# A change to a kernel

A Trainium2 kernel in raw Bass. Each change is traced through the code before it is run; then its result is given, and at the end why.

## The inputs

From the reference program:

~~~python
D_MODEL = 1024
BATCH = 1
SEQ = 512
DEPTH = 1
DA_HEADS = 8
DA_HEAD_DIM = 64
DA_V_DIM = 2 * DA_HEAD_DIM
DA_QK = DA_HEADS * 2 * DA_HEAD_DIM
DA_WIDTH = DA_HEADS * DA_V_DIM
DN_HEADS = 8
DN_KEY_DIM = 128
DN_VAL_DIM = 128
DN_QK = DN_HEADS * DN_KEY_DIM
DN_WIDTH = DN_HEADS * DN_VAL_DIM
DN_CONV = 4
DN_CHUNK = 64
MEM_LEN = 256
CA_HEADS = 4
CA_HEAD_DIM = 256
CA_WIDTH = CA_HEADS * CA_HEAD_DIM
N_BRANCH = 3
BRANCH_WIDTH = 1024
D_FF = 4 * D_MODEL
REL_BUCKETS = 32
REL_MAX_EXACT = 16
REL_MAX_DIST = 128
Q_BLOCK = 128
EPS = 1e-6
IN_SPLITS = (DA_QK, DA_QK, DA_WIDTH,
             DN_QK, DN_QK, DN_WIDTH, DN_WIDTH,
             DN_HEADS, DN_HEADS,
             CA_WIDTH,
             N_BRANCH * D_MODEL)
IN_WIDTH = sum(IN_SPLITS)
SPLIT_IDX = tuple(int(i) for i in np.cumsum(IN_SPLITS)[:-1])
kernel_name = "hybrid_diffattn_gdn_memxattn_gated_merge"
_drawn_inputs = setup_inputs
def setup_inputs(seed: int = 0) -> dict:
    key = jax.random.key(seed)
    ks = jax.random.split(key, 24)
    nrm = jax.random.normal
    f32 = jnp.float32
    return {
        "x": nrm(ks[0], (BATCH, SEQ, D_MODEL), f32),
        "mem": nrm(ks[1], (BATCH, MEM_LEN, D_MODEL), f32),
        "rel_bias": 0.5 * nrm(ks[2], (REL_BUCKETS, DA_HEADS), f32),
        "w_in": nrm(ks[3], (DEPTH, D_MODEL, IN_WIDTH), f32) * D_MODEL ** -0.5,
        "conv_w": nrm(ks[4], (DEPTH, DN_CONV, 2 * DN_QK + DN_WIDTH), f32) * DN_CONV ** -0.5,
        "dn_a_log": jnp.log(jax.random.uniform(ks[5], (DEPTH, DN_HEADS), f32, 1.0, 16.0)),
        "dn_dt_bias": 0.1 * nrm(ks[6], (DEPTH, DN_HEADS), f32),
        "dn_norm_g": 1.0 + 0.1 * nrm(ks[7], (DEPTH, DN_VAL_DIM), f32),
        "da_lambda": 0.1 * nrm(ks[8], (DEPTH, 4, DA_HEAD_DIM), f32),
        "da_subln_g": 1.0 + 0.1 * nrm(ks[9], (DEPTH, DA_V_DIM), f32),
        "mem_norm_g": 1.0 + 0.1 * nrm(ks[10], (DEPTH, D_MODEL), f32),
        "w_mem_kv": nrm(ks[11], (DEPTH, D_MODEL, 2 * CA_WIDTH), f32) * D_MODEL ** -0.5,
        "w_branch": nrm(ks[12], (DEPTH, N_BRANCH, BRANCH_WIDTH, D_MODEL), f32) * BRANCH_WIDTH ** -0.5,
        "w_out": nrm(ks[13], (DEPTH, D_MODEL, D_MODEL), f32) * D_MODEL ** -0.5,
        "ln_mix_pre": 1.0 + 0.1 * nrm(ks[14], (DEPTH, D_MODEL), f32),
        "ln_mix_post": 1.0 + 0.1 * nrm(ks[15], (DEPTH, D_MODEL), f32),
        "ln_ff_pre": 1.0 + 0.1 * nrm(ks[16], (DEPTH, D_MODEL), f32),
        "ln_ff_post": 1.0 + 0.1 * nrm(ks[17], (DEPTH, D_MODEL), f32),
        "w_ff1": nrm(ks[18], (DEPTH, D_MODEL, D_FF), f32) * D_MODEL ** -0.5,
        "w_ff2": nrm(ks[19], (DEPTH, D_FF, D_MODEL), f32) * D_FF ** -0.5,
    }
def setup_inputs(seed=0):
    import zlib
    import numpy as np
    out = dict(_drawn_inputs(seed))
    spreads = {}
    factors = {'dn_dt_bias': 36.675,
     'mem_norm_g': 4.746,
     'dn_a_log': 3.177,
     'dn_norm_g': 4.55,
     'da_subln_g': 2.768}
    for name, (base, spread) in spreads.items():
        noise = np.random.default_rng([zlib.crc32(name.encode()), seed]).standard_normal(out[name].shape)
        drawn = base * np.exp(spread * noise) if base else spread * noise
        out[name] = __import__('jax').numpy.asarray(drawn.astype(out[name].dtype))
    for name, factor in factors.items():
        out[name] = (out[name] * factor).astype(out[name].dtype)
    return out
~~~

## The kernel

This version passes the check below. Parts that the changes do not touch are left out, as marked.

~~~python
import math
from contextlib import ExitStack
import numpy as np
import concourse.bass as bass
from concourse import mybir
F32 = mybir.dt.float32
F32R = mybir.dt.float32r
I32 = mybir.dt.int32
ALU = mybir.AluOpType
ACT = mybir.ActivationFunctionType
AX_X = mybir.AxisListType.X
P = 128
D = 1024
S = 512
KT = D // P
ST = S // P
MEM = 256
MT = MEM // P
DFF = 4 * D
HA, DA = 8, 64
HB = 8
HC = 4
EPS = 1e-6
LAM_INIT = 0.8 - 0.6 * math.exp(-0.3 * 0)
BUCKETS, MAX_EXACT, MAX_DIST = 32, 16, 128
SPAN = 3 * P
NEG = -1e30
NM = 7
COL = {"aq": 0, "ak": D, "av": 2 * D, "dq": 3 * D, "dk": 4 * D, "dv": 5 * D, "dz": 6 * D,
       "ba": 7 * D, "cq": 7 * D + 2 * HB, "gate": 8 * D + 2 * HB}
RAW, SPL = 3, 3
C_ID, C_UPTO, C_AFTER, C_MASK0, C_CAUS = 0, 1, 2, 3, 3 + NM
NCONST = 4 + NM
PC_PRE, PC_MEM, PC_FF = 0, 8, 16
PC_SUB, PC_DNG = 24, 25
PC_CONV = 26
PC_ALOG = PC_CONV + 96
PC_DTB = PC_ALOG + HB
PC_LAM = PC_DTB + HB
NPAR = PC_LAM + 4 * DA
PARTS = {"mv": "A", "cs": "AD", "ct": "A", "cv": "A", "av": "A", "as0": "A", "as1": "AD", "at": "A",
         "ap": "AD", "ay": "A",
# ... lines 43 to 49 stand in the diff
        out += [("cs", h), ("ct", h), ("cv", h)]
    for h in range(HA):
        out += [("av", h), ("as0", h), ("as1", h), ("at", h), ("ap", h), ("ay", h)]
    return out
def delta_steps():
    out = []
    for p in range(HB // 2):
# ... lines 57 to 62 left out
        for c in range(ST):
            if c:
                out.append(("sa", p, c))
            out.append(("sb", p, c))
        out.append(("dO", p, 0))
# ... lines 68 to 83 stand in the diff
    evac = {}
    need_free = {}
    for p in range(1, HB // 2):
        for k in ("dq", "dk", "dv"):
# ... lines 88 to 97 left out
    need_tile[("mv", 0)] = need_tile[("mv", 1)] = ("mv", KT - 1)
    for h in range(HC):
        need_tile[("cs", h)] = ("cq", 2 * h + 1)
# ... lines 101 to 103 left out
        need_tile[("dq", p, 0)] = ("dv", 2 * p + 1)
        need_tile[("dO", p, 0)] = ("dz", 2 * p + 1)
# ... lines 106 to 109 left out
    now = []
    half = 0
    slot = 0
    while todo or gates or now or ai < len(attn) or di < len(delta) or finish.get(slot):
        if not now:
            if todo and all(need_free.get(t) is None or need_free[t] in done for t in todo[0][:1]):
                now = list(todo.pop(0))
            elif gates:
# ... lines 118 to 125 stand in the diff
                evac[t] = slot
# ... lines 127 to 133 stand in the diff
            if t is None or evac.get(t, slot + 9) < slot:
                sa = ai
                done[attn[ai]] = slot
                a_next = slot + COVER.get(attn[ai][0], 1)
                ai += 1
        if di < len(delta) and slot >= d_next:
            t = need_tile.get(delta[di])
            if t is None or evac.get(t, slot + 9) < slot:
                sd = di
# ... lines 143 to 149 left out
    tiles, slots, need_free = plan_mixing()
    n_mix = len(tiles)
    tiles = list(tiles)
# ... lines 153 to 155 left out
    for half in range(2):
# ... lines 157 to 171 left out
def along(ap, n):
    return view(ap, [list(ap.ap[1]), [0, n]])
def over(ap, m):
    return view(ap, [[0, m], list(ap.ap[1])])
def flat(ap3):
    return ap3.rearrange("p a b -> p (a b)")
def build(nc, weights, x, mem, w_ba, params, consts, onehot, relb, post_g, y_dram, gate_dram, f_dram, frep_dram, out):
    TILES, N_MIX, SLOTS, NEED_FREE = plan_tiles()
# ... lines 180 to 187 left out
    conv_tiles = [t for t in range(N_MIX) if TILES[t][0] in ("dq", "dk", "dv")]
# ... lines 189 to 193 left out
    SC_A = DA ** -0.5
    SC_C = (D // HC) ** -0.5
    with ExitStack() as ctx:
        def sem(name):
            return ctx.enter_context(nc.semaphore(name))
        def sb_in(c):
            return lambda name, shape, dt=F32: c.enter_context(nc.sbuf_tensor(name, shape, dt))
        sb = sb_in(ctx)
        acc = ctx.enter_context(nc.psum_tensor("acc", [P, 2, 512], F32))
        ps_a = ctx.enter_context(nc.psum_tensor("ps_a", [P, 3, 512], F32))
        ps_d = ctx.enter_context(nc.psum_tensor("ps_d", [P, 3, 512], F32))
        side = [ps_a, ps_d]
# ... lines 206 to 208 left out
        cst = sb("cst", [P, NCONST, P])
        par = sb("par", [P, NPAR])
        ones = sb("ones", [P, P])
        sml = sb("sml", [P, 160])
        smd = sb("smd", [P, 96])
        ident = cst[:, C_ID, :]
        mix = ExitStack()
        sm = sb_in(mix)
        n_hi = sm("n_hi", [P, KT, S], F32R)
        n_lo = sm("n_lo", [P, KT, S], F32R)
        strip = sm("strip", [P, HA, 2 * P])
        beta = sm("beta", [P, HB, ST])
        hbeta = sm("hbeta", [P, HB, ST])
        gdec = sm("gdec", [P, HB, ST])
# ... lines 223 to 233 left out
        vnew = sm("vnew", [P, 2, P])
        first = ExitStack()
# ... lines 236 to 244 stand in the diff
        sd_ = sb_in(dl)
        names = ["Q", "SCR", "K", "KB", "V", "QT", "QDT", "KTT", "KBT", "ET", "LT", "AT", "TT"]
        B = {n: sd_("d_" + n, [P, 8, P]) for n in names}
        Q, SCR, K, KB, V, QT, QDT, KTT, KBT, ET, LT, AT, TT = (B[n] for n in names)
        XT, TN, Z, U, WT, O = KBT, QT, KTT, Q, SCR, LT
        c1 = ExitStack()
        sc_ = sb_in(c1)
        mk_T = sc_("mk_T", [P, KT, MEM])
# ... lines 253 to 258 stand in the diff
        p_a = sa_("p_a", [P, 2, 10 * P])
        wT = sa_("wT", [P, 10 * P])
# ... lines 261 to 266 left out
        w_ba_sb = s3("w_ba_sb", [P, KT, 2 * HB])
        wb_hi = s3("wb_hi", [P, KT, 2 * HB], F32R)
        wb_lo = s3("wb_lo", [P, KT, 2 * HB], F32R)
# ... lines 270 to 277 left out
        onehot_sb = strip[0:BUCKETS, 0:2, :].rearrange("p a b -> p (a b)")[:, 0:SPAN]
# ... lines 279 to 296 left out
        h1 = sl("h1", [P, ST, D])
# ... lines 298 to 307 left out
        late.close()
        ld = [sem(f"ld{i}") for i in range(RAW)]
        hi_ready = sem("hi_ready")
# ... lines 311 to 318 stand in the diff
        ach = sem("ach")
        pch = sem("pch")
        su_sq = sem("su_sq")
        su_norm = sem("su_norm")
        su_tr = sem("su_tr")
        su_full = sem("su_full")
        su_hi = sem("su_hi")
        su_lo = sem("su_lo")
        ba_split = sem("ba_split")
        ba_mm = sem("ba_mm")
        ba_act = sem("ba_act")
        ba_dve = sem("ba_dve")
        g_ready = sem("g_ready")
        g_mm = sem("g_mm")
        g_exp = sem("g_exp")
        f_mm = sem("f_mm")
        f_sb = sem("f_sb")
# ... lines 336 to 339 left out
        lam_sum = sem("lam_sum")
        lam_exp = sem("lam_exp")
# ... lines 342 to 372 left out
        n2n = sem("n2n")
        tr2 = sem("tr2")
# ... lines 375 to 381 stand in the diff
        hl_ok = sem("hl_ok")
        f_ev = sem("f_ev")
# ... lines 384 to 388 left out
        LAMS, LAME, NLAM = smd[:, 2:4], smd[:, 4:6], smd[:, 6:7]
        relb_sb = sml[0:BUCKETS, 32:32 + HA]
        ealog = sml[:, 64:64 + HB]
        f_row = qkv_T[0:HA, 1, 2, 0:SPAN]
        p_a_scr = flat(conv_o[:, 0])
        lam_prod = z_t[:, 0:2 * DA].rearrange("p (a d) -> p a d", a=2)
# ... lines 395 to 408 stand in the diff
            return {0: q * P, 1: 512 + q * P, 2: 1024 + q * P, 3: 512}[kt]
        def t_pack(kt, q):
# ... lines 411 to 416 left out
            t += k
        L_F1 = [32, 56]
# ... lines 419 to 444 stand in the diff
                    sp.dma_start(f_dram, f_row).then_inc(f_out, 16)
                elif step == 1:
                    sp.wait_ge(f_out, 16)
                    sp.dma_start(frep_dram, bass.AP(tensor=f_dram.tensor, offset=f_dram.offset,
                                                    ap=[[SPAN, HA], [0, P], [1, SPAN]])).then_inc(f_rep, 16)
                elif step == 2:
                    sp.wait_ge(f_rep, 16)
# ... lines 452 to 479 left out
            for r, (tile, t0, k) in enumerate(LATE):
                if r < N_BR:
                    b, m = r // KT, r % KT
                    if r in Y_AT:
                        n = Y_AT[r]
                        if n:
                            sp.wait_ge(yl_ready, KT * n)
                        sp.dma_start(y_raw[:], y_dram[BR[n]]).then_inc(y_in[n], 16)
                    if r >= 3:
                        sp.wait_ge(gated, r - 2)
                    sp.dma_start(g_in[:, r % 3], gate_dram[tile[1]]).then_inc(gin[r % 3], 16)
                if r == N_BR + 2:
# ... lines 492 to 498 stand in the diff
                sp.wait_ge(fin, i + 1)
                sp.dma_start(out[i * P:(i + 1) * P, :], h1[:, i]).then_inc(o_done, 16)
            sp.wait_ge(o_done, 16 * ST)
        @block.gpsimd
        def _(pool):
            def split_lo(t):
                if t < NT:
                    pool.wait_ge(hi_ready, t + 1)
                    if t >= SPL:
                        pool.wait_ge(tile_used, t - SPL + 1)
                    nc.gpsimd.tensor_tensor(w_lo[:, t % SPL], w_raw[:, t % RAW],
                                            w_hi[:, t % SPL].bitcast(F32), ALU.subtract).then_inc(lo_ready, 1)
# ... lines 511 to 527 stand in the diff
                    return
                pool.wait_ge(d_mm, i + 1)
                heads = slice(2 * p, 2 * p + 2)
                if kind == "dv":
                    pool.wait_ge(g_exp, 1)
# ... lines 533 to 561 left out
            for r, (tile, t0, k) in enumerate(LATE):
# ... lines 563 to 572 left out
                if r == N_BR + KT - 1:
                    for i in range(ST):
                        pool.wait_ge(n2h, i + 1)
                        nc.gpsimd.tensor_tensor(n2_lo[:, :, i * P:(i + 1) * P], blocks(tok[:]),
                                                n2_hi[:, :, i * P:(i + 1) * P].bitcast(F32),
                                                ALU.subtract).then_inc(n2l, 1)
                if tile[0] == "f1":
                    f = tile[1]
                    pool.wait_ge(hh_ok, f + 1)
                    nc.gpsimd.tensor_tensor(h_lo[:, f % 16], sq[:, f % 2], h_hi[:, f % 16].bitcast(F32),
# ... lines 583 to 603 stand in the diff
            nc.scalar.activation(LAME, LAMS, ACT.Exp).then_inc(lam_exp, 1)
            act.wait_ge(ba_dve, 1)
            nc.scalar.activation(ba[:, 0], ba[:, 0], ACT.Tanh, scale=0.5)
            nc.scalar.activation(ba[:, 2], ba[:, 2], ACT.Exp)
            nc.scalar.activation(ealog, par[:, PC_ALOG:PC_ALOG + HB], ACT.Exp).then_inc(ba_act, 1)
            def evacuate(t):
                kind, j = TILES[t]
                bank = acc[:, t % 2]
                act.wait_ge(tile_used, t + 1)
# ... lines 613 to 693 left out
            def delta(i):
# ... lines 695 to 705 left out
                else:
                    dst = {"dq": Q, "dk": K, "dqT": QT, "dqd": QDT, "dkT": KTT, "dkb": KBT, "T1": TN, "Tc": TN,
                           "Za": Z, "dU": U, "dW": WT}[kind]
                    last = nc.scalar.copy(flat(dst[:]), two(ps_d))
                last.then_inc(d_act, 1)
            for n, (main, ev, fi, sa, sd) in enumerate(SLOTS):
# ... lines 712 to 718 stand in the diff
                if fi is not None:
                    finish(fi)
                if sa is not None:
                    attn(sa)
                if sd is not None:
# ... lines 724 to 730 left out
            for i in range(ST):
                act.wait_ge(tr1, i + 1)
                nc.scalar.activation(junk[:], two(side[i % 2]), ACT.Square,
                                     accum_out=sml[:, 96 + i:97 + i]).then_inc(ss1, 1)
# ... lines 735 to 751 left out
        def _(dve):
            n_own = [0]
            def link(ins):
                n_own[0] += 1
                ins.then_inc(vch, 1)
                dve.wait_ge(vch, n_own[0])
# ... lines 758 to 765 left out
            def split_hi(t):
                if t < NT:
                    dve.wait_ge(ld[t % RAW], 16 * (t // RAW + 1))
                    if t >= SPL:
# ... lines 770 to 810 stand in the diff
            V_.tensor_tensor(ba[:, 2], ba[:, 2], ba[:, 1], ALU.min).then_inc(ba_dve, 1)
            dve.wait_ge(lam_exp, 1)
            link(V_.tensor_tensor(NLAM, LAME[:, 1:2], LAME[:, 0:1], ALU.subtract))
            link(V_.tensor_scalar(NLAM, NLAM, LAM_INIT, None, ALU.subtract))
            dve.wait_ge(ba_act, 1)
            V_.tensor_scalar(beta[:], ba[:, 0], 0.5, 0.5, ALU.mult, ALU.add)
            V_.tensor_scalar(hbeta[:], ba[:, 0], 0.25, 0.25, ALU.mult, ALU.add)
            link(V_.tensor_scalar(ba[:, 3], ba[:, 2], 2.0, None, ALU.add))
            link(V_.reciprocal(ba[:, 4], ba[:, 3]))
            link(V_.tensor_tensor(ba[:, 4], ba[:, 4], ba[:, 2], ALU.mult))
            link(V_.tensor_tensor(ba[:, 5], ba[:, 4], ba[:, 4], ALU.mult))
            link(V_.tensor_scalar(ba[:, 3], ba[:, 5], 1.0 / 17, None, ALU.mult))
            for n in range(15, 1, -2):
                link(V_.scalar_tensor_tensor(out=ba[:, 3], in0=ba[:, 3], scalar=1.0 / n, in1=ba[:, 5],
                                             op0=ALU.add, op1=ALU.mult))
            link(V_.scalar_tensor_tensor(out=ba[:, 3], in0=ba[:, 3], scalar=1.0, in1=ba[:, 4], op0=ALU.add, op1=ALU.mult))
            link(V_.tensor_scalar(ba[:, 1], ba[:, 1], 0.0, None, ALU.max))
            link(V_.scalar_tensor_tensor(out=ba[:, 1], in0=ba[:, 3], scalar=2.0, in1=ba[:, 1], op0=ALU.mult, op1=ALU.add))
            V_.scalar_tensor_tensor(out=gdec[:], in0=ba[:, 1], scalar=-1.0, in1=along(ealog, ST),
                                    op0=ALU.mult, op1=ALU.mult).then_inc(g_ready, 1)
            def conv(t):
                kind, h = TILES[t]
                n = n_conv[t]
                col = PC_CONV + 4 * ({"dq": 0, "dk": 8, "dv": 16}[kind] + h)
# ... lines 835 to 837 left out
                for j in (1, 2, 3):
                    ins = V_.scalar_tensor_tensor(out=y, in0=conv_x[:, n % 2, j:j + S], scalar=par[:, col + j:col + j + 1],
# ... lines 840 to 850 left out
                    V_.scalar_tensor_tensor(out=conv_o[:, ("dq", "dk", "dv").index(kind), h % 2],
                                            in0=conv_x[:, n % 2, 3:3 + S], scalar=1.0, in1=conv_y[:, n % 2],
                                            op0=ALU.add, op1=ALU.mult).then_inc(co_ready, 1)
# ... lines 854 to 911 left out
            def delta(i):
# ... lines 913 to 921 left out
                elif kind == "dk":
                    dve.wait_ge(d_act, dA[i + 1])
                    link(scale_by_norm(K, 1.0, 4 * EPS, 1.0))
                    last = V_.tensor_tensor(KB[:], K[:], along(flat(beta[:, heads]), P), ALU.mult)
# ... lines 926 to 931 stand in the diff
                    link(V_.tensor_tensor(SCR[:], LT[:], over(cst[:, C_MASK0, :], 8), ALU.mult))
                    last = V_.tensor_tensor(TT[:], over(ident, 8), SCR[:], ALU.subtract)
# ... lines 934 to 954 left out
                elif kind == "dO":
                    dve.wait_ge(z_ready, 2 * (p + 1))
                    last = V_.scalar_tensor_tensor(out=flat(ET[:]), in0=two(ps_d), scalar=GDN, in1=flat(zs[:]),
                                                   op0=ALU.mult, op1=ALU.mult)
                last.then_inc(d_dve, 1)
            for main, ev, fi, sa, sd in SLOTS:
                if ev is not None:
                    split_hi(ev + SPL)
                    if ev in n_conv:
                        conv(ev)
                if fi is not None:
                    finish(fi)
# ... lines 967 to 982 left out
            for r, (tile, t0, k) in enumerate(LATE):
# ... lines 984 to 987 left out
                bank = acc[:, r % 2]
                if r < N_BR:
# ... lines 990 to 992 left out
                    if b == 0:
                        V_.tensor_tensor(mix_acc[:, m], bank, g_in[:, r % 3], ALU.mult).then_inc(gated, 1)
                    else:
                        V_.tensor_tensor(g_tmp[:], bank, g_in[:, r % 3], ALU.mult).then_inc(gated, 1)
                        dve.wait_ge(gated, r + 1)
                        ins = V_.tensor_tensor(mix_acc[:, m], mix_acc[:, m], g_tmp[:], ALU.add)
                        link(ins)
                        if b == 2:
# ... lines 1001 to 1007 stand in the diff
                            dve.wait_ge(n2l, i)
                        rms_rows(i, 96, post[:, 0])
                        V_.tensor_tensor(h1[:, i], h1[:, i], tok[:], ALU.add).then_inc(t1d, 1)
                        dve.wait_ge(ss2, i + 1)
                        v, rr, tm = sml[:, 100 + i:101 + i], sml[:, 112:113], sml[:, 113:114]
                        link(V_.tensor_scalar(v, v, 1.0 / D, EPS, ALU.mult, ALU.add))
                        rsqrt(rr, v, tm)
                        V_.tensor_scalar(rows[:], h1[:, i], rr, None, ALU.mult).then_inc(n2n, 1)
# ... lines 1016 to 1027 left out
                elif tile[0] == "f2":
                    dve.wait_ge(tile_used, tiles_of(r + 1))
                    m = tile[1] % KT
                    if r < L_F2[0] + KT:
                        V_.tensor_copy(f_T[:, m], bank).then_inc(f_ev, 1)
                    else:
                        V_.tensor_tensor(f_T[:, m], f_T[:, m], bank, ALU.add).then_inc(f_ev, 1)
            for i in range(ST):
                dve.wait_ge(ss3, i + 1)
                rms_rows(i, 104, post[:, 1])
                V_.tensor_tensor(h1[:, i], h1[:, i], tok[:], ALU.add).then_inc(fin, 1)
                dve.wait_ge(fin, i + 1)
# ... lines 1040 to 1077 stand in the diff
                        k_wait(k)
                    wh, wl = w_hi[:, t % SPL, k], w_lo[:, t % SPL, k]
                    mm(bank, wh, hi_of(k), start=start and k == 0, stop=False)
                    mm(bank, wh, lo_of(k), start=False, stop=False)
                    last = mm(bank, wl, hi_of(k), start=False, stop=stop and k == KT - 1)
# ... lines 1083 to 1098 stand in the diff
                if i:
                    pe.wait_ge(a_act, aA[i])
                    if aD[i]:
                        pe.wait_ge(a_dve, aD[i])
                if kind == "mv":
                    if h == 0:
                        pe.wait_ge(acc_free, TILES.index(("mv", KT - 1)) + 1)
# ... lines 1106 to 1151 left out
            def delta(i):
# ... lines 1153 to 1156 left out
                    if dP[i]:
                        pe.wait_ge(d_pool, dP[i])
# ... lines 1159 to 1166 stand in the diff
                elif kind in ("dqT", "dqd", "dkT", "dkb", "T1", "Tc", "dO"):
                    src = {"dqT": Q, "dqd": Q, "dkT": K, "dkb": KB, "T1": TT, "Tc": TT, "dO": O}[kind]
# ... lines 1169 to 1181 left out
                elif kind == "sb":
                    for hh in range(2):
# ... lines 1184 to 1187 left out
                        mm(o_ps, AT[:, 4 * hh + c], vn, start=c == 0, stop=True)
                    for hh in range(2):
                        vn = vnew[:, hh] if c else U[:, 4 * hh]
# ... lines 1191 to 1201 stand in the diff
                if sa is not None:
                    attn(sa)
                if sd is not None:
                    delta(sd)
            for r, (tile, t0, k) in enumerate(LATE):
                bank = acc[:, r % 2]
# ... lines 1208 to 1309 left out
    tiles = plan_tiles()[0]
# ... lines 1311 to 1313 left out
    params = np.empty((P, NPAR), np.float32)
# ... lines 1315 to 1325 left out
    w_ba = w_in[:, COL["ba"]:COL["ba"] + 2 * HB].reshape(KT, P, 2 * HB).transpose(1, 0, 2)
# ... lines 1327 to 1332 left out
    ins = [nc.dram_tensor(k, v.shape, F32, kind="ExternalInput").ap() for k, v in arrays.items()]
# ... lines 1334 to 1341 left out
~~~

## The check

Each version is built for the chip and then run in the instruction-level simulator with its race detector on. The run must end, and the outputs must be finite and agree with the reference within bounds. A version can fail by a data race, a semaphore race, a deadlock, NaN or inf, wrong values, a read of memory that it has not written, or a refusal by the build. The simulator fills memory that was never written with NaN and refuses most reads of bytes that still belong to an earlier tile.

## Change 1, to the kernel above

~~~diff
--- before.py
+++ after.py
@@ -43,7 +43,7 @@
          "dq": "AD", "dk": "AD", "dv": "DP", "dE": "A", "dqT": "AD", "dqd": "A", "dkT": "AP",
          "dkb": "AP", "dL": "D", "dA": "DP", "T1": "A", "Za": "A", "Wb": "DP", "Wl": "D", "Tc": "A",
          "dU": "A", "dW": "A", "sa": "D", "sb": "AD", "dO": "D"}
-COVER = {"cs": 3, "cv": 2, "as0": 3, "as1": 4, "at": 2, "ap": 2, "dq": 2, "dk": 2}
+COVER = {"cs": 3, "cv": 2, "as0": 3, "as1": 4, "at": 2, "ap": 2, "dq": 2, "dk": 3, "dO": 2}
 def attn_steps():
     out = [("mv", 0), ("mv", 1)]
     for h in range(HC):
@@ -68,16 +68,16 @@
     return out
 def plan_mixing():
     attn, delta = attn_steps(), delta_steps()
-    groups = [[("mk", j) for j in range(KT)] + [("mv", j) for j in range(KT)]]
+    mem = [("mk", j) for j in range(KT)] + [("mv", j) for j in range(KT)]
     def pair(p):
         return [(k, 2 * p + i) for k in ("dq", "dk", "dv") for i in range(2)]
     def z(p):
         return [("dz", 2 * p + i) for i in range(2)]
     def a(h):
         return [("aq", h), ("ak", h), ("av", h)]
-    groups += [pair(0), z(0), [("cq", 0), ("cq", 1)], [("cq", 2), ("cq", 3)],
-               [("cq", 4), ("cq", 5)], [("cq", 6), ("cq", 7)], a(0), a(1), pair(1), z(1), a(2), a(3),
-               a(4), pair(2), z(2), a(5), a(6), pair(3), a(7), z(3)]
+    groups = [pair(0), mem, [("cq", 0), ("cq", 1)], z(0), [("cq", 2), ("cq", 3)],
+              [("cq", 4), ("cq", 5)], [("cq", 6), ("cq", 7)], a(0), a(1), pair(1), z(1), a(2), a(3),
+              a(4), pair(2), z(2), a(5), a(6), pair(3), a(7), z(3)]
     gates = [("gate", i * KT + m) for i in (2, 0, 1) for m in range(KT)]
     tiles, slots = [], []
     done = {}
@@ -118,8 +118,9 @@
                 now = [gates.pop(0)]
         main = ev = None
         if now:
-            main = (len(tiles), half)
-            if half == 1:
+            short = now[0][0] in ("mk", "mv")
+            main = (len(tiles), None if short else half)
+            if half == 1 or short:
                 t = now.pop(0)
                 tiles.append(t)
                 ev = len(tiles) - 1
@@ -127,7 +128,7 @@
                 if t[0] in ("dq", "dk", "dv", "dz"):
                     finish[slot + 1] = ev
                     evac[t] = slot + 1
-            half ^= 1
+            half = 0 if short else half ^ 1
         sa = sd = None
         if ai < len(attn) and slot >= a_next:
             t = need_tile.get(attn[ai])
@@ -236,9 +237,7 @@
         sf = sb_in(first)
         x_tok = sf("x_tok", [P, ST, D])
         m_tok = sf("m_tok", [P, MT, D])
-        m_hi = sf("m_hi", [P, KT, MEM], F32R)
-        m_lo = sf("m_lo", [P, KT, MEM], F32R)
-        full = sf("full", [P, 2, S])
+        full = sf("full", [P, 2, KT, P])
         ba = sf("ba", [P, 6, HB, ST])
         first.close()
         dl = ExitStack()
@@ -253,6 +252,12 @@
         mv_tok = sc_("mv_tok", [P, MT, D])
         p_c = sc_("p_c", [P, ST, MEM])
         pT_c = sc_("pT_c", [P, MT, S])
+        c1.close()
+        c1 = ExitStack()
+        sc_ = sb_in(c1)
+        sc_("mk_T_place", [P, KT, MEM])
+        m_hi = sc_("m_hi", [P, KT, MEM], F32R)
+        m_lo = sc_("m_lo", [P, KT, MEM], F32R)
         c1.close()
         c2 = ExitStack()
         sa_ = sb_in(c2)
@@ -311,8 +316,9 @@
         lo_ready = sem("lo_ready")
         tile_used = sem("tile_used")
         acc_free = sem("acc_free")
-        in_par, in_x, in_mem, in_oh, in_ba, in_relb, in_cst = (
-            sem(n) for n in ("in_par", "in_x", "in_mem", "in_oh", "in_ba", "in_relb", "in_cst"))
+        in_par, in_mem, in_oh, in_ba, in_relb, in_id, in_cst = (
+            sem(n) for n in ("in_par", "in_mem", "in_oh", "in_ba", "in_relb", "in_id", "in_cst"))
+        in_x = [sem(f"in_x{i}") for i in range(ST)]
         ones_set = sem("ones_set")
         pad_set = sem("pad_set")
         vch = sem("vch")
@@ -375,7 +381,7 @@
         n2f = sem("n2f")
         n2h = sem("n2h")
         n2l = sem("n2l")
-        in_x2, in_post = sem("in_x2"), sem("in_post")
+        in_h1, in_post = sem("in_h1"), sem("in_post")
         relu_ok = sem("relu_ok")
         sq_ok = sem("sq_ok")
         hh_ok = sem("hh_ok")
@@ -395,14 +401,16 @@
         BR = (2, 0, 1)
         N_BR = 3 * KT
         Y_AT = {0: 0, 2: 1, KT: 2}
-        G_SLOT = 8
-        BIAS_SLOTS = [10, 16, 26]
+        G_SLOT = 11
+        BIAS_SLOTS = [9, 14, 20]
         GSUB, GDN = smd[:, 7:8], smd[:, 8:9]
         mxa, nba = smd[:, 16:20], smd[:, 20:24]
         sma, rca = smd[:, 24:32], smd[:, 32:40]
         ssa, rsa, tma = smd[:, 40:44], smd[:, 44:48], smd[:, 48:52]
         ssd, rsd, tmd = smd[:, 56:64], smd[:, 64:72], smd[:, 72:80]
-        N_SU = MT * 2 + KT
+        N_SU = ST + MT
+        MEM_SLOTS = [1, 2]
+        BA_SLOT, F_SLOT = 4, 6
         bank_of = {3: 0, 2: 512 + 128, 1: 1024 + 256, 0: 512}
         pack_of = {0: 0, 1: P, 2: 3 * P, 3: 6 * P}
         def t_bank(kt, q):
@@ -419,26 +427,34 @@
         L_F2 = [48, 72]
         def tiles_of(n):
             return LATE[n][1] if n < len(LATE) else NT
+        def row_parts(j):
+            if j < ST:
+                return n_hi[:, :, j * P:(j + 1) * P], n_lo[:, :, j * P:(j + 1) * P]
+            return m_hi[:, :, (j - ST) * P:(j - ST + 1) * P], m_lo[:, :, (j - ST) * P:(j - ST + 1) * P]
         def two(ps):
             return flat(ps[:])[:, 0:1024]
         def blocks(ap):
             return ap.rearrange("p (a b) -> p a b", b=P)
         @block.sync
         def _(sp):
-            sp.dma_start(m_tok[:], mem.rearrange("(t p) d -> p t d", p=P)).then_inc(in_mem, 16)
-            sp.dma_start(cst[:], consts).then_inc(in_cst, 16)
-            sp.dma_start(par[:], params).then_inc(in_par, 16)
-            sp.dma_start(x_tok[:], x.rearrange("(t p) d -> p t d", p=P)).then_inc(in_x, 16)
-            sp.dma_start(w_ba_sb[:], w_ba).then_inc(in_ba, 16)
-            sp.dma_start(onehot_sb, onehot).then_inc(in_oh, 16)
-            sp.dma_start(relb_sb, relb).then_inc(in_relb, 16)
+            for i in range(ST):
+                sp.dma_start(x_tok[:, i], x[i * P:(i + 1) * P]).then_inc(in_x[i], 16)
+                if i == 0:
+                    sp.dma_start(cst[:, C_ID], consts[:, C_ID]).then_inc(in_id, 16)
+                    sp.dma_start(par[:], params).then_inc(in_par, 16)
             def load(t):
                 if t < NT:
                     if t >= RAW:
                         sp.wait_ge(lo_ready, t - RAW + 1)
                     sp.dma_start(w_raw[:, t % RAW], weights[t]).then_inc(ld[t % RAW], 16)
-            for t in range(RAW):
-                load(t)
+            load(0)
+            sp.dma_start(w_ba_sb[:], w_ba).then_inc(in_ba, 16)
+            load(1)
+            sp.dma_start(m_tok[:], mem.rearrange("(t p) d -> p t d", p=P)).then_inc(in_mem, 16)
+            load(2)
+            sp.dma_start(cst[:, C_ID + 1:], consts[:, C_ID + 1:]).then_inc(in_cst, 16)
+            sp.dma_start(onehot_sb, onehot).then_inc(in_oh, 16)
+            sp.dma_start(relb_sb, relb).then_inc(in_relb, 16)
             def bias(step):
                 if step == 0:
                     sp.wait_ge(f_sb, 1)
@@ -492,7 +508,7 @@
                     sp.wait_ge(tile_used, tiles_of(N_BR))
                     sp.wait_ge(mxl_ready, KT)
                     sp.dma_start(post[:], post_g).then_inc(in_post, 16)
-                    sp.dma_start(h1[:], x.rearrange("(t p) d -> p t d", p=P)).then_inc(in_x2, 16)
+                    sp.dma_start(h1[:], x.rearrange("(t p) d -> p t d", p=P)).then_inc(in_h1, 16)
                 for j in range(k):
                     load(t0 + j + RAW)
             for i in range(ST):
@@ -511,17 +527,12 @@
             nc.gpsimd.memset(ones[:], 1.0).then_inc(ones_set, 1)
             nc.gpsimd.memset(conv_x[:, :, 0:3], 0.0).then_inc(pad_set, 1)
             for j in range(N_SU):
-                pool.wait_ge(su_full, j + 1)
-                pool.wait_ge(su_hi, j + 1)
-                if j < 4:
-                    dst, hi = m_lo[:, 2 * j:2 * j + 2], m_hi[:, 2 * j:2 * j + 2]
-                    src = full[:, j % 2].rearrange("p (a b) -> p a b", a=2)
-                else:
-                    dst, hi, src = n_lo[:, j - 4], n_hi[:, j - 4], full[:, j % 2]
-                nc.gpsimd.tensor_tensor(dst, src, hi.bitcast(F32), ALU.subtract).then_inc(su_lo, 1)
-                if j == 3:
+                if j == ST:
                     for t in range(SPL):
                         split_lo(t)
+                pool.wait_ge(su_hi, j + 1)
+                hi, lo = row_parts(j)
+                nc.gpsimd.tensor_tensor(lo, full[:, j % 2], hi.bitcast(F32), ALU.subtract).then_inc(su_lo, 1)
             def delta(i):
                 kind, p, lv = DELTA[i]
                 if "P" not in PARTS[kind]:
@@ -583,21 +594,27 @@
                                             ALU.subtract).then_inc(hl_ok, 1)
         @block.scalar
         def _(act):
-            act.wait_ge(in_mem, 16)
-            for i in range(MT + ST):
-                if i == MT:
-                    act.wait_ge(in_x, 16)
-                src = m_tok[:, i] if i < MT else x_tok[:, i - MT]
-                if i:
-                    act.wait_ge(su_sq, i)
-                nc.scalar.activation(p_a_scr, src, ACT.Square, accum_out=sml[:, i:i + 1]).then_inc(su_sq, 1)
-            for j in range(N_SU):
+            def square(j):
+                if j < ST:
+                    act.wait_ge(in_x[j], 16)
+                else:
+                    act.wait_ge(in_mem, 16)
+                if j:
+                    act.wait_ge(su_sq, j)
+                nc.scalar.activation(p_a_scr, x_tok[:, j] if j < ST else m_tok[:, j - ST], ACT.Square,
+                                     accum_out=sml[:, j:j + 1]).then_inc(su_sq, 1)
+            def row_hi(j):
                 act.wait_ge(su_full, j + 1)
-                if j < 4:
-                    ins = nc.scalar.copy(m_hi[:, 2 * j:2 * j + 2], full[:, j % 2].rearrange("p (a b) -> p a b", a=2))
-                else:
-                    ins = nc.scalar.copy(n_hi[:, j - 4], full[:, j % 2])
-                ins.then_inc(su_hi, 1)
+                nc.scalar.copy(row_parts(j)[0], full[:, j % 2]).then_inc(su_hi, 1)
+            for j in range(ST):
+                square(j)
+                if j:
+                    row_hi(j - 1)
+            row_hi(ST - 1)
+            for j in range(ST, N_SU):
+                square(j)
+            for j in range(ST, N_SU):
+                row_hi(j)
             act.wait_ge(f_mm, 1)
             nc.scalar.mul(f_row, ps_a[0:HA, 0, 0:SPAN], 1.0 / SC_A).then_inc(f_sb, 1)
             act.wait_ge(lam_sum, 1)
@@ -712,7 +729,7 @@
                 if n == G_SLOT:
                     act.wait_ge(g_mm, 1)
                     for m, dst in enumerate((e_in, e_tail, e_all)):
-                        last = nc.scalar.activation(flat(dst[:]), ps_d[:, 0, m * 32:(m + 1) * 32], ACT.Exp)
+                        last = nc.scalar.activation(flat(dst[:]), ps_d[:, 2, m * 32:(m + 1) * 32], ACT.Exp)
                     last.then_inc(g_exp, 1)
                 if ev is not None:
                     evacuate(ev)
@@ -770,41 +787,41 @@
                         dve.wait_ge(tile_used, t - SPL + 1)
                         dve.wait_ge(lo_ready, t - SPL + 1)
                     V_.tensor_copy(w_hi[:, t % SPL], w_raw[:, t % RAW]).then_inc(hi_ready, 1)
-            for i0, n, rows_t in ((0, MT, m_tok), (MT, ST, x_tok)):
-                dve.wait_ge(su_sq, i0 + n)
-                v, r, tm = sml[:, i0:i0 + n], sml[:, 8 + i0:8 + i0 + n], sml[:, 16 + i0:16 + i0 + n]
+            def normalise(j):
+                dve.wait_ge(su_sq, j + 1)
+                v, r, tm = sml[:, j:j + 1], sml[:, 8 + j:9 + j], sml[:, 16 + j:17 + j]
                 link(V_.tensor_scalar(v, v, 1.0 / D, EPS, ALU.mult, ALU.add))
                 rsqrt(r, v, tm)
-                for i in range(n):
-                    V_.tensor_scalar(rows_t[:, i], rows_t[:, i], r[:, i:i + 1], None, ALU.mult).then_inc(su_norm, 1)
-                if i0 == 0:
-                    dve.wait_ge(in_par, 16)
-                for j in range(4) if i0 == 0 else range(4, N_SU):
-                    dve.wait_ge(su_tr, j + 1)
-                    if j >= 2:
-                        dve.wait_ge(su_lo, j - 1)
-                    bank = side[(j // 3) % 2][:, j % 3]
-                    if j < 4:
-                        V_.tensor_scalar(full[:, j % 2, 0:MEM], bank[:, 0:MEM],
-                                         par[:, PC_MEM + 2 * j:PC_MEM + 2 * j + 1], None, ALU.mult)
-                        last = V_.tensor_scalar(full[:, j % 2, MEM:S], bank[:, MEM:S],
-                                                par[:, PC_MEM + 2 * j + 1:PC_MEM + 2 * j + 2], None, ALU.mult)
-                    else:
-                        last = V_.tensor_scalar(full[:, j % 2], bank, par[:, PC_PRE + j - 4:PC_PRE + j - 3], None, ALU.mult)
-                    last.then_inc(su_full, 1)
-                if i0 == 0:
-                    for t in range(SPL):
-                        split_hi(t)
-                    dve.wait_ge(in_ba, 16)
-                    link(V_.tensor_copy(wb_hi[:], w_ba_sb[:]))
-                    V_.tensor_tensor(wb_lo[:], w_ba_sb[:], wb_hi[:].bitcast(F32), ALU.subtract).then_inc(ba_split, 1)
-                    lamv = par[:, PC_LAM:PC_LAM + 4 * DA].rearrange("p (a b d) -> p a b d", a=2, b=2)
-                    link(V_.tensor_tensor(lam_prod, lamv[:, :, 0], lamv[:, :, 1], ALU.mult))
-                    V_.reduce_sum(LAMS, lam_prod, AX_X).then_inc(lam_sum, 1)
-                    V_.tensor_scalar(GSUB, par[:, PC_SUB:PC_SUB + 1], 1.0 - LAM_INIT, None, ALU.mult)
-                    V_.tensor_scalar(GDN, par[:, PC_DNG:PC_DNG + 1], 0.5, None, ALU.mult)
+                rows_in = x_tok[:, j] if j < ST else m_tok[:, j - ST]
+                V_.tensor_scalar(rows_in, rows_in, r, None, ALU.mult).then_inc(su_norm, 1)
+            def gain(j):
+                dve.wait_ge(su_tr, j + 1)
+                if j >= 2:
+                    dve.wait_ge(su_lo, j - 1)
+                g = par[:, PC_PRE:PC_PRE + KT] if j < ST else par[:, PC_MEM:PC_MEM + KT]
+                V_.tensor_tensor(full[:, j % 2], blocks(two(side[j % 2])), along(g, P), ALU.mult).then_inc(su_full, 1)
+            dve.wait_ge(in_par, 16)
+            for j in range(ST):
+                normalise(j)
+                if j:
+                    gain(j - 1)
+            gain(ST - 1)
+            for t in range(SPL):
+                split_hi(t)
+            for j in range(ST, N_SU):
+                normalise(j)
+            for j in range(ST, N_SU):
+                gain(j)
+            dve.wait_ge(in_ba, 16)
+            link(V_.tensor_copy(wb_hi[:], w_ba_sb[:]))
+            V_.tensor_tensor(wb_lo[:], w_ba_sb[:], wb_hi[:].bitcast(F32), ALU.subtract).then_inc(ba_split, 1)
+            lamv = par[:, PC_LAM:PC_LAM + 4 * DA].rearrange("p (a b d) -> p a b d", a=2, b=2)
+            link(V_.tensor_tensor(lam_prod, lamv[:, :, 0], lamv[:, :, 1], ALU.mult))
+            V_.reduce_sum(LAMS, lam_prod, AX_X).then_inc(lam_sum, 1)
+            V_.tensor_scalar(GSUB, par[:, PC_SUB:PC_SUB + 1], 1.0 - LAM_INIT, None, ALU.mult)
+            V_.tensor_scalar(GDN, par[:, PC_DNG:PC_DNG + 1], 0.5, None, ALU.mult)
             dve.wait_ge(ba_mm, 1)
-            bav = ps_d[:, 0, 0:ST * 2 * HB].rearrange("p (c h) -> p h c", c=ST)
+            bav = ps_a[:, 2, 0:ST * 2 * HB].rearrange("p (c h) -> p h c", c=ST)
             V_.tensor_copy(ba[:, 0], bav[:, 0:HB])
             link(V_.tensor_tensor(ba[:, 1], bav[:, HB:2 * HB], along(par[:, PC_DTB:PC_DTB + HB], ST), ALU.add))
             link(V_.tensor_scalar(ba[:, 2], ba[:, 1], -1.0, None, ALU.mult))
@@ -926,6 +943,7 @@
                 elif kind == "dv":
                     last = V_.tensor_tensor(V[:], ps, along(flat(hbeta[:, heads]), P), ALU.mult)
                 elif kind == "dqT":
+                    dve.wait_ge(g_exp, 1)
                     last = V_.tensor_tensor(Q[:], Q[:], along(flat(e_in[:, heads]), P), ALU.mult)
                 elif kind == "dL":
                     link(V_.tensor_tensor(LT[:], ps, ET[:], ALU.mult))
@@ -1001,7 +1019,7 @@
                             V_.tensor_copy(mx_hi[:, m], mix_acc[:, m]).then_inc(mxh_ready, 1)
                 elif r == N_BR + KT - 1:
                     dve.wait_ge(in_post, 16)
-                    dve.wait_ge(in_x2, 16)
+                    dve.wait_ge(in_h1, 16)
                     for i in range(ST):
                         dve.wait_ge(ss1, i + 1)
                         if i:
@@ -1040,38 +1058,35 @@
         @block.tensor
         def _(pe):
             mm = nc.tensor.matmul
-            pe.wait_ge(in_cst, 16)
-            for j in range(N_SU):
-                bank = side[(j // 3) % 2][:, j % 3]
-                if j >= 6:
-                    pe.wait_ge(su_full, j - 5)
-                if j < 4:
-                    pe.wait_ge(su_norm, MT)
-                    for u in range(2):
-                        for i in range(MT):
-                            last = nc.tensor.transpose(bank[:, u * MEM + i * P:u * MEM + (i + 1) * P],
-                                                       m_tok[:, i, (2 * j + u) * P:(2 * j + u + 1) * P], ident)
-                else:
-                    pe.wait_ge(su_norm, MT + ST)
-                    for i in range(ST):
-                        last = nc.tensor.transpose(bank[:, i * P:(i + 1) * P],
-                                                   x_tok[:, i, (j - 4) * P:(j - 3) * P], ident)
+            def transpose_rows(j):
+                pe.wait_ge(su_norm, j + 1)
+                if j >= 2:
+                    pe.wait_ge(su_full, j - 1)
+                src = x_tok[:, j] if j < ST else m_tok[:, j - ST]
+                for m in range(KT):
+                    last = nc.tensor.transpose(side[j % 2][:, m // 4, (m % 4) * P:(m % 4 + 1) * P],
+                                               src[:, m * P:(m + 1) * P], ident)
                 last.then_inc(su_tr, 1)
-            pe.wait_ge(in_oh, 16)
-            pe.wait_ge(in_relb, 16)
-            pe.wait_ge(su_full, N_SU)
-            pe.wait_ge(su_hi, N_SU)
-            mm(ps_a[0:HA, 0, 0:SPAN], relb_sb, onehot_sb, start=True, stop=True).then_inc(f_mm, 1)
-            pe.wait_ge(ba_split, 1)
-            pe.wait_ge(su_lo, N_SU)
-            for c in range(ST):
-                dst = ps_d[:, 0, c * 2 * HB:(c + 1) * 2 * HB]
-                for k in range(KT):
-                    hi, lo = n_hi[:, k, c * P:(c + 1) * P], n_lo[:, k, c * P:(c + 1) * P]
-                    mm(dst, hi, wb_hi[:, k], start=k == 0, stop=False)
-                    mm(dst, hi, wb_lo[:, k], start=False, stop=False)
-                    last = mm(dst, lo, wb_hi[:, k], start=False, stop=k == KT - 1)
-            last.then_inc(ba_mm, 1)
+            def beta_and_decay():
+                pe.wait_ge(ba_split, 1)
+                for c in range(ST):
+                    dst = ps_a[:, 2, c * 2 * HB:(c + 1) * 2 * HB]
+                    for k in range(KT):
+                        hi, lo = n_hi[:, k, c * P:(c + 1) * P], n_lo[:, k, c * P:(c + 1) * P]
+                        mm(dst, hi, wb_hi[:, k], start=k == 0, stop=False)
+                        mm(dst, hi, wb_lo[:, k], start=False, stop=False)
+                        last = mm(dst, lo, wb_hi[:, k], start=False, stop=k == KT - 1)
+                last.then_inc(ba_mm, 1)
+            def bias_values():
+                pe.wait_ge(in_oh, 16)
+                pe.wait_ge(in_relb, 16)
+                pe.wait_ge(su_full, N_SU)
+                pe.wait_ge(su_lo, N_SU)
+                mm(ps_a[0:HA, 0, 0:SPAN], relb_sb, onehot_sb, start=True, stop=True).then_inc(f_mm, 1)
+            pe.wait_ge(in_id, 16)
+            for j in range(ST):
+                transpose_rows(j)
+            pe.wait_ge(su_lo, ST)
             def weight_tile(bank, t, ks, hi_of, lo_of, start, stop, k_wait=None):
                 for k in ks:
                     if k_wait is not None:
@@ -1083,16 +1098,17 @@
                 return last
             def main_half(t, half):
                 kind = TILES[t][0]
-                if half == 0:
+                if half != 1:
                     pe.wait_ge(lo_ready, t + 1)
                     if t >= 2:
                         pe.wait_ge(acc_free, t - 1)
-                ks = range(half * KT // 2, (half + 1) * KT // 2)
+                ks = range(KT) if half is None else range(half * KT // 2, (half + 1) * KT // 2)
                 if kind in ("mk", "mv"):
+                    pe.wait_ge(su_lo, N_SU)
                     last = weight_tile(acc[:, t % 2, 0:MEM], t, ks, lambda k: m_hi[:, k], lambda k: m_lo[:, k], True, True)
                 else:
                     last = weight_tile(acc[:, t % 2], t, ks, lambda k: n_hi[:, k], lambda k: n_lo[:, k], True, True)
-                if half == 1:
+                if half != 0:
                     last.then_inc(tile_used, 1)
             def attn(i):
                 kind, h = ATTN[i]
@@ -1159,8 +1175,6 @@
                 dst = [ps_d[:, m // 4, (m % 4) * P:(m % 4 + 1) * P] for m in range(8)]
                 if kind in ("dq", "dk", "dv"):
                     pe.wait_ge(co_ready, 6 * (p + 1))
-                    if i == 0:
-                        pe.wait_ge(g_exp, 1)
                     for m in range(8):
                         last = nc.tensor.transpose(dst[m], conv_o[:, ("dq", "dk", "dv").index(kind), m // 4,
                                                                   (m % 4) * P:(m % 4 + 1) * P], ident)
@@ -1191,11 +1205,18 @@
                         last = mm(ps_d[:, 1, hh * P:(hh + 1) * P], K[:, 4 * hh + c], vn, start=True, stop=True)
                 last.then_inc(d_mm, 1)
             for n, (main, ev, fi, sa, sd) in enumerate(SLOTS):
+                if n in MEM_SLOTS:
+                    transpose_rows(ST + MEM_SLOTS.index(n))
+                if n == BA_SLOT:
+                    beta_and_decay()
+                if n == F_SLOT:
+                    bias_values()
                 if n == G_SLOT:
                     pe.wait_ge(g_ready, 1)
+                    pe.wait_ge(in_cst, 16)
                     pe.wait_ge(ones_set, 1)
                     for m, w in enumerate((cst[:, C_UPTO, :], cst[:, C_AFTER, :], ones[:])):
-                        last = mm(ps_d[:, 0, m * 32:(m + 1) * 32], w, flat(gdec[:]), start=True, stop=True)
+                        last = mm(ps_d[:, 2, m * 32:(m + 1) * 32], w, flat(gdec[:]), start=True, stop=True)
                     last.then_inc(g_mm, 1)
                 if main is not None:
                     main_half(*main)
~~~

### Trace

Step 1. Inventory, in diff order.
- `COVER`: `dk` 2 to 3, `dO` gains 2. This only moves delta slots.
- `plan_mixing`: `pair(0)` now comes first, then `mem` (16 tiles), then `cq`, `z(0)` and the rest.
- Slot maker: `mk`/`mv` tiles take one slot with half `None`; other tiles keep two slots.
- SBUF: `m_hi`/`m_lo` move to an overlay behind an 8 KiB `mk_T_place`; `full` becomes `[P, 2, KT, P]`.
- Semaphores: `in_x` becomes four, `in_id` is new, `in_x2` is renamed `in_h1`.
- Constants: `G_SLOT` 11, `BIAS_SLOTS` 9/14/20, `N_SU` 6, `MEM_SLOTS` 1/2, `BA_SLOT` 4, `F_SLOT` 6; helper `row_parts`.
- Sync: loads split and reordered. The `h1` load uses `in_h1`.
- Pool: six row splits, with three `split_lo` calls before row 4.
- Scalar: `square`/`row_hi` interleaved. The gate exponentials read `ps_d[:, 2]`.
- Vector: `normalise`/`gain` by row. `bav` reads `ps_a[:, 2]`. `dqT` waits `g_exp`.
- Tensor: `transpose_rows`, `beta_and_decay` and `bias_values` become functions, the last two called inside the slot loop. `main_half` knows `None`; `g_exp` leaves delta 0.

Step 2. Space. `full` goes from 2*512*4 = 4096 to 2*8*128*4 = 8192 bytes per partition. `m_hi` and `m_lo` leave `first`, each 8*256*4 = 8192 bytes. `first` now holds 16384 + 8192 + 8192 + 768 = 33536 bytes, and the `B` tensors of `dl` take 13*4096 = 53248 bytes. The overlay placed after them cannot touch `x_tok`, `m_tok`, `full` or `ba` if `dl` starts where `first` did. The growth is negative.

Step 3. Does the overlay of `m_hi`/`m_lo` meet its own consumers? `mk_T_place` has the shape of `mk_T`, so key tiles evacuated into `mk_T` miss `m_hi`. `mv_tok` and `p_c` are written by attention steps, and the first of these waits `acc_free` for `("mv", KT - 1)`. By then every mem tile has been read. The base of `w_ba_sb` is left out, so its overlap with this place cannot be judged.

Step 4. Row setup, first trips. The vector engine waits `in_par`, then `normalise(0)` waits `su_sq` 1, fed by `square(0)` after `in_x[0]`. `transpose_rows(0)` waits `su_norm` 1 and `in_id`, and fills banks 0 and 1 of `ps_a`. `gain(0)` waits `su_tr` 1 and writes `full[:, 0]`. `row_hi(0)` waits `su_full` 1, and the Pool waits `su_hi` 1. Shapes: `blocks(two(side))` is [P, 8, 128], `along(g, P)` is [P, 8, 128], `full[:, j % 2]` is [P, 8, 128]. One PSUM tensor input on the vector engine is legal.

Step 5. Middle trip, j = 2. `transpose_rows(2)` reuses `ps_a` and waits `su_full` 1, which `gain(0)` gave. `gain(2)` reuses `full[:, 0]` and waits `su_lo` 1. Pool's row 0 split itself waited `su_hi` 1, so both readers are finished. The scalar order square(0), square(1), row_hi(0), square(2), row_hi(1) needs nothing from a row that it has not yet squared.

Step 6. Last rows. After row 3 the tensor engine waits `su_lo` 4 and enters the slots. Pool does `split_lo(0..2)`, needing `hi_ready` 3, which the vector engine gives after `gain(3)`. `transpose_rows(4)` at slot 1 waits `su_norm` 5 and `su_full` 3; `transpose_rows(5)` at slot 2 waits `su_norm` 6 and `su_full` 4. `gain(4)` and `gain(5)` follow. All six rows therefore reach `su_lo` 6, and the scalar engine leaves `row_hi(5)`.

Step 7. What are the first slots? At slot 0, `now` is `pair(0)`, whose `need_free` entries start at p = 1 in the printed loop. Then `main = (0, 0)`. Slot 1 gives (0, 1) with `ev = 0`; slots 2 and 3 give tile 1 with `ev = 1`; slot 4 gives (2, 0), slot 5 (2, 1), slot 6 (3, 0). Before the change the `f_mm` matmul stood ahead of the whole loop.

Step 8. Scalar engine between setup and slots. The unchanged lines are `act.wait_ge(f_mm, 1)`, the `f_row` multiply, `act.wait_ge(lam_sum, 1)`, the `LAME` exponential, `act.wait_ge(ba_dve, 1)`, and `ba_act`; only then comes `for n, (...) in enumerate(SLOTS)` with `evacuate(ev)`. The scalar queue is in order, so no evacuation happens before `f_mm` reaches 1.

Step 9. Tensor engine at slot 4. `beta_and_decay()` waits `ba_split`, which the vector engine provides after `gain(5)`, so `ba_mm` is raised. Next comes `main_half(2, 0)`: `half != 1`, `lo_ready` 3 is met, and t = 2 gives `pe.wait_ge(acc_free, 1)`. `bias_values()`, the only line raising `f_mm`, is reached at `n == F_SLOT`, slot 6.

Step 10. Can `acc_free` reach 1 otherwise? Tile 0 sits in `acc[:, 0]` and is drained by the scalar engine's `evacuate(0)` in slot 1 of its own loop. The increment line is inside the part left out, but `evacuate` is the function that takes `bank = acc[:, t % 2]`. The vector engine's `conv` works on `conv_x`, which follows from that evacuation, and never on `acc`. The vector engine is itself held before its slots: it passes `ba_mm`, raises `ba_dve`, then waits `lam_exp`, which stands behind `f_mm` on the scalar queue. Pool and the DMA queue do not reach PSUM; the Trainium skill's PSUM page says neither can. Nothing else can drain tile 0.

Step 11. The cycle is thus: tensor waits `acc_free` 1 at slot 4; scalar waits `f_mm` 1 before any slot; `f_mm` comes from tensor at slot 6. It depends on no timing.

Step 12. Remaining places. `g_mm` at slot 11 writes `ps_d` bank 2, while delta 0 transposes into banks 0 and 1, so losing its `g_exp` wait is harmless there; delta 0 also needs tile `("dv", 1)`, evacuated at slot 12. `dqT` reads `e_in` behind its new wait. `consts[:, C_ID + 1:]` is loaded before `in_cst` is waited at `G_SLOT`. `h1` uses `in_h1` on both sides. `h_*` and late parts are untouched.

Step 13. Weighing. The setup rows are ordered, and the unsettled overlap (`w_ba_sb`) cannot be shown. The circular wait of steps 8 to 11 holds on every schedule and is met at slot 4, before any attention or delta work. The forecast is that the run stops with tensor, scalar and vector engines waiting for ever.

Verdict before the run: it deadlocks (chance of passing: 4 in 100).

### Result

The version deadlocked.

~~~text
DeadlockException: Deadlock detected!
simulate(): machine quiescent with 47 timeline(s) still parked — deadlock:
  core 0 I-1528: parked on SemWait { wait: SyncWait { sync_type: semaphore, id: 136, ant_name: Some("f_mm"), wait_mode: sem_ge_imm, wait_value: Some(1), wait_reg: None }, receive_overhead_ns: 8 }
  core 0 I-2674: parked on SemWait { wait: SyncWait { sync_type: semaphore, id: 143, ant_name: Some("lam_exp"), wait_mode: sem_ge_imm, wait_value: Some(1), wait_reg: None }, receive_overhead_ns: 7 }
  core 0 I-5811: parked on SemWait { wait: SyncWait { sync_type: semaphore, id: 106, ant_name: Some("acc_free"), wait_mode: sem_ge_imm, wait_value: Some(1), wait_reg: None }, receive_overhead_ns: 29 }
[cut]
~~~

## Trying a fix

Step 11 of the trace found this cycle. The message's scalar wait is f_mm at least 1, vector's is lam_exp at least 1, and tensor's is acc_free at least 1; the rest is cut. F_SLOT = 6 comes too late: f_mm must precede main_half(2, 0) at slot 4.

~~~diff
--- before.py
+++ after.py
@@ -411,5 +411,5 @@
         N_SU = ST + MT
         MEM_SLOTS = [1, 2]
-        BA_SLOT, F_SLOT = 4, 6
+        BA_SLOT, F_SLOT = 4, 4
         bank_of = {3: 0, 2: 512 + 128, 1: 1024 + 256, 0: 512}
         pack_of = {0: 0, 1: P, 2: 3 * P, 3: 6 * P}
~~~

At slot 4 both calls now precede the acc_free wait, so ba_mm and f_mm let scalar and vector finish their preludes and scalar evacuate tile 0. Rows 4 and 5 are transposed by slot 2, so su_full and su_lo can reach 6. The bias product uses ps_a bank 0 after gain(4), and beta uses bank 2. The remaining risk is a hidden overlap of m_hi or m_lo with buffers whose lines are left out. Chance of passing: 82 in 100.

The patched version passed the check.

The run confirms that issuing the bias product at slot 4, ahead of `main_half(2, 0)`, removes the wait cycle; the patched version was not run on a chip. The patch cures the fault. It gives up the two-slot distance between `beta_and_decay()` and `bias_values()`, and scalar and vector still finish their preludes before their slots. Moving the scalar wait on `f_mm`, with the `f_row` multiply that needs it, into that engine's slot loop after `evacuate(0)` is another place to mend; ahead of `evacuate(0)` the cycle would remain.

## Why change 1 failed

The rule comes from the code and the message: an engine's queue is held by its wait, and here each increment lies behind the other queue's wait. In the kernel before the change the bias matmul preceded all slots on the tensor queue, so the scalar prelude could finish before any tile needed draining. A chip would hang too: the Trainium skill's page on debugging hangs names unsatisfiable semaphore waits as a cause.

The trace in hindsight. The forecast was right, and steps 8 to 11 decided it.

One side remark is off. Step 12 says tile `("dv", 1)` is "evacuated at slot 12". It is tile 5, its halves take slots 10 and 11, and `evacuate(ev)` is called in slot 11; 12 is the planner's `evac[t] = slot + 1`. The finding does not depend on it. Step 1's remark that the `COVER` change "only moves delta slots" is wider than the printed lines show: the planner holds a tile group back until its `need_free` step is in `done`, so a later delta step could also move main tiles where `need_free` names one, and those entries are left out. The first tiles have no such entry in the printed loop, so slots 0 to 6 stand.

Step 10 rested on an unprinted `acc_free` increment, which the parked wait supports. Step 3 left the place of `w_ba_sb` open, and step 2 assumed where `dl` starts. The deadlock settles neither; the patched version passed without altering any allocation.

To carry over. When a producer is moved from a setup phase into a slot loop on one engine, check every consumer wait on the other engines that still stands before their loop, and whether the producer's earlier slots need work from inside those loops.
